# A change to a kernel

A Trainium2 kernel in Tile. Each change is traced through the code before it is run; then its result is given, and at the end why.

## The inputs

From the reference program:

~~~python
D_MODEL = 2048
BATCH = 1
SEQ = 256
DEPTH = 1
MEM_LEN = 256
BRANCH_W = D_MODEL // 2
N_BRANCH = 4
MOBA_HEADS = 8
MOBA_HEAD_DIM = BRANCH_W // MOBA_HEADS
MOBA_BLOCK = 256
MOBA_TOPK = 3
MOBA_Q_CHUNK = 16
CONV_WIDTH = 3
DSA_HEADS = 8
DSA_HEAD_DIM = BRANCH_W // DSA_HEADS
IDX_HEADS = 4
IDX_DIM = 64
DSA_TOPK_MAX = 256
DSA_Q_CHUNK = 64
MEM_HEADS = 4
MEM_HEAD_DIM = BRANCH_W // MEM_HEADS
EPS = 1e-6
SPLIT_SIZES = (BRANCH_W,) * 14 + (IDX_HEADS * IDX_DIM, IDX_DIM, IDX_HEADS) + (D_MODEL,) * N_BRANCH
IN_COLS = 14 * BRANCH_W + IDX_HEADS * IDX_DIM + IDX_DIM + IDX_HEADS + N_BRANCH * D_MODEL
kernel_name = 'hybrid_moba_conv_dsa_memory_gated'
_drawn_inputs = setup_inputs
def setup_inputs(seed: int = 0) -> dict:
    key = jax.random.key(seed)
    ks = jax.random.split(key, 11)
    f32 = jnp.float32
    x = jax.random.normal(ks[0], (BATCH, SEQ, D_MODEL), f32)
    mem = jax.random.normal(ks[1], (BATCH, MEM_LEN, D_MODEL), f32)
    ln_g = 1.0 + 0.02 * jax.random.normal(ks[2], (DEPTH, D_MODEL), f32)
    w_in = jax.random.normal(ks[3], (DEPTH, D_MODEL, IN_COLS), f32) * D_MODEL ** -0.5
    conv_w = jax.random.normal(ks[4], (DEPTH, CONV_WIDTH, BRANCH_W), f32) * CONV_WIDTH ** -0.5
    conv_b = 0.02 * jax.random.normal(ks[5], (DEPTH, BRANCH_W), f32)
    mem_ln_g = 1.0 + 0.02 * jax.random.normal(ks[6], (DEPTH, D_MODEL), f32)
    w_mem_kv = jax.random.normal(ks[7], (DEPTH, D_MODEL, 2 * BRANCH_W), f32) * D_MODEL ** -0.5
    w_branch = jax.random.normal(ks[8], (DEPTH, N_BRANCH, BRANCH_W, D_MODEL), f32) * BRANCH_W ** -0.5
    w_out = jax.random.normal(ks[9], (DEPTH, D_MODEL, D_MODEL), f32) * D_MODEL ** -0.5
    final_g = 1.0 + 0.02 * jax.random.normal(ks[10], (D_MODEL,), f32)
    return {'x': x, 'mem': mem, 'ln_g': ln_g, 'w_in': w_in, 'conv_w': conv_w, 'conv_b': conv_b,
            'mem_ln_g': mem_ln_g, 'w_mem_kv': w_mem_kv, 'w_branch': w_branch, 'w_out': w_out,
            'final_g': final_g}
def setup_inputs(seed=0):
    import zlib
    import numpy as np
    out = dict(_drawn_inputs(seed))
    spreads = {}
    factors = {'ln_g': 3.618, 'conv_b': 34.32, 'mem_ln_g': 24.45, 'final_g': 8.206}
    for name, (base, spread) in spreads.items():
        noise = np.random.default_rng([zlib.crc32(name.encode()), seed]).standard_normal(out[name].shape)
        drawn = base * np.exp(spread * noise) if base else spread * noise
        out[name] = __import__('jax').numpy.asarray(drawn.astype(out[name].dtype))
    for name, factor in factors.items():
        out[name] = (out[name] * factor).astype(out[name].dtype)
    return out
~~~

## The kernel

This version passes the check below.

~~~python
from contextlib import ExitStack
import concourse.bass as bass
import concourse.tile as tile
from concourse import mybir
from concourse.masks import make_identity
from concourse._compat import with_exitstack
F32 = mybir.dt.float32
F32R = mybir.dt.float32r
AF = mybir.ActivationFunctionType
ALU = mybir.AluOpType
AX = mybir.AxisListType
P = 128
T = 256
D = 2048
W = 1024
KC = D // P
NB = 512
EPS = 1e-6
NEG = -1e30
TAKEN = -3e38
A_Q, A_K, A_V, A_G = 0, W, 2 * W, 3 * W
C_B, C_C, C_H, C_G = 4 * W, 5 * W, 6 * W, 7 * W
S_Q, S_K, S_V, S_G = 8 * W, 9 * W, 10 * W, 11 * W
M_Q, M_G = 12 * W, 13 * W
I_ALL = 14 * W
N_IDX = 324
R_0 = 14 * W + N_IDX
BR_A, BR_C, BR_S, BR_M = 0, 1, 2, 3
TOPK = 64
@with_exitstack
def hybrid_kernel(ctx, tc, x, xT, mem, memT, ln_g, mem_ln_g, w_in, conv_w, conv_b, w_mem_kv,
                  w_branch, w_out, final_g, out):
    nc = tc.nc
    PS = bass.MemoryType.PSUM
    const = ctx.enter_context(tc.tile_pool(name="const", bufs=1))
    big = ctx.enter_context(tc.tile_pool(name="big", bufs=1))
    rawp = ctx.enter_context(tc.tile_pool(name="rawp", bufs=3))
    spl = ctx.enter_context(tc.tile_pool(name="spl", bufs=4))
    tmp = ctx.enter_context(tc.tile_pool(name="tmp", bufs=2))
    ps_acc = ctx.enter_context(tc.tile_pool(name="ps_acc", bufs=2, space=PS))
    ps_s = ctx.enter_context(tc.tile_pool(name="ps_s", bufs=2, space=PS))
    ps_1 = ctx.enter_context(tc.tile_pool(name="ps_1", bufs=1, space=PS))
    g_x = const.tile([P, KC], F32, name="g_x")
    g_m = const.tile([P, KC], F32, name="g_m")
    cw = const.tile([P, 3, 8], F32, name="cw")
    cb = const.tile([P, 8], F32, name="cb")
    nc.scalar.dma_start(out=g_x, in_=ln_g)
    nc.gpsimd.dma_start(out=g_m, in_=mem_ln_g)
    nc.gpsimd.dma_start(out=cw, in_=conv_w)
    nc.gpsimd.dma_start(out=cb, in_=conv_b)
    ident = const.tile([P, P], F32, name="ident")
    make_identity(nc, ident)
    mhalf = const.tile([P, 2], F32, name="mhalf")
    nc.gpsimd.memset(mhalf, -0.5)
    mask_a = const.tile([P, 384], F32, name="mask_a")
    nc.gpsimd.memset(mask_a, 0.0)
    nc.gpsimd.affine_select(out=mask_a[:, 0:128], in_=mask_a[:, 0:128], compare_op=ALU.is_ge,
                            fill=NEG, base=0, pattern=[[-1, 128]], channel_multiplier=1)
    nc.gpsimd.affine_select(out=mask_a[:, 128:384], in_=mask_a[:, 128:384], compare_op=ALU.is_ge,
                            fill=NEG, base=128, pattern=[[-1, 256]], channel_multiplier=1)
    def split_weights(src, nk, c, fine=False):
        raw = rawp.tile([P, 4, NB], F32, name="raw", tag="raw")[:, :nk, :c]
        v = src.rearrange("(k p) c -> p k c", p=P)
        step = 1 if fine else nk
        for k in range(0, nk, step):
            nc.sync.dma_start(out=raw[:, k:k + step], in_=v[:, k:k + step])
        parts = []
        for k0 in range(0, nk, 2):
            hi = spl.tile([P, 2, NB], F32R, name="hi", tag="hi")[:, :, :c]
            lo = spl.tile([P, 2, NB], F32R, name="lo", tag="lo")[:, :, :c]
            s = 1 if fine else 2
            for k in range(0, 2, s):
                nc.scalar.copy(out=hi[:, k:k + s], in_=raw[:, k0 + k:k0 + k + s])
                nc.vector.tensor_sub(out=lo[:, k:k + s], in0=raw[:, k0 + k:k0 + k + s],
                                     in1=hi[:, k:k + s].bitcast(F32))
            parts += [(hi[:, k], lo[:, k], k0 + k) for k in range(2)]
        return parts
    def split_tokens(src, g, hi, lo, k0, nk, fine=False):
        raw = rawp.tile([P, 4, NB], F32, name="raw", tag="raw")[:, :nk, :T]
        v = src[k0 * P:(k0 + nk) * P].rearrange("(k p) t -> p k t", p=P)
        step = 1 if fine else nk
        for k in range(0, nk, step):
            nc.sync.dma_start(out=raw[:, k:k + step], in_=v[:, k:k + step])
        for k in range(nk):
            gs = g[:, k0 + k:k0 + k + 1]
            nc.scalar.activation(out=hi[:, k0 + k], in_=raw[:, k], func=AF.Copy, scale=gs)
            nc.vector.scalar_tensor_tensor(out=lo[:, k0 + k], in0=raw[:, k], scalar=gs,
                                           in1=hi[:, k0 + k].bitcast(F32),
                                           op0=ALU.mult, op1=ALU.subtract)
    def split(hi, lo, src):
        nc.scalar.copy(out=hi, in_=src)
        nc.vector.tensor_sub(out=lo, in0=src, in1=hi.bitcast(F32))
    def project_t(src, ah, al, c, nk=KC, hook=None):
        acc = ps_acc.tile([P, 4, T], F32, name="acc", tag="acc")
        for q in range(nk // 4):
            if hook is not None:
                hook(q)
            for hi, lo, k in split_weights(src[q * 512:(q + 1) * 512], 4, c, hook is not None and q == 0):
                k += q * 4
                last = k == nk - 1
                for j, c0 in enumerate(range(0, c, P)):
                    c1 = min(c0 + P, c)
                    o = acc[:c1 - c0, j, :]
                    nc.tensor.matmul(o, lhsT=hi[:, c0:c1], rhs=ah[:, k], start=(k == 0 and j % 2 == 0),
                                     stop=False, skip_group_check=True)
                    nc.tensor.matmul(o, lhsT=hi[:, c0:c1], rhs=al[:, k], start=False,
                                     stop=False, skip_group_check=True)
                    nc.tensor.matmul(o, lhsT=lo[:, c0:c1], rhs=ah[:, k], start=False,
                                     stop=last, skip_group_check=True)
        return acc
    def project(src, ah, al, nk=KC):
        acc = ps_acc.tile([P, 2, NB], F32, name="acc", tag="acc")
        for q in range(nk // 4):
            for hi, lo, k in split_weights(src[q * 512:(q + 1) * 512], 4, NB):
                k += q * 4
                for t in range(2):
                    ts = slice(t * P, (t + 1) * P)
                    nc.tensor.matmul(acc[:, t], lhsT=ah[:, k, ts], rhs=hi, start=(k == 0), stop=False)
                    nc.tensor.matmul(acc[:, t], lhsT=ah[:, k, ts], rhs=lo, start=False, stop=False)
                    nc.tensor.matmul(acc[:, t], lhsT=al[:, k, ts], rhs=hi, start=False, stop=(k == nk - 1))
        return acc
    def inv_rms(src, name):
        ss = const.tile([P, 2], F32, name=name + "_ss")
        for t in range(2):
            raw = rawp.tile([P, D], F32, name="raw", tag="raw")
            nc.sync.dma_start(out=raw, in_=src[t * P:(t + 1) * P])
            nc.scalar.activation(out=raw, in_=raw, func=AF.Square, accum_out=ss[:, t:t + 1])
        col = const.tile([P, 2], F32, name=name + "_col")
        nc.vector.tensor_scalar(ss, ss, 1.0 / D, EPS, op0=ALU.mult, op1=ALU.add)
        nc.gpsimd.tensor_tensor(out=col, in0=ss, in1=mhalf, op=ALU.pow)
        row = const.tile([P, T], F32, name=name + "_row")
        pr = ps_s.tile([P, T], F32, name="pr", tag="s")
        for t in range(2):
            nc.tensor.transpose(pr[:, t * P:(t + 1) * P], col[:, t:t + 1].to_broadcast([P, P]), ident)
        nc.vector.tensor_copy(out=row, in_=pr)
        return col, row
    def rows(r, n):
        return r.unsqueeze(1).to_broadcast([P, n, T])
    x_h = big.tile([P, KC, T], F32R, name="x_h", tag="xh")
    x_l = big.tile([P, KC, T], F32R, name="x_l", tag="xl")
    def w_cols(c0, c=NB):
        return w_in[:, c0:c0 + c]
    stats = {}
    def to_heads(name, c0, hook=None, src=None, ah=None, al=None, row="x"):
        dst = big.tile([P, 8, T], F32, name=name, tag=name)
        for b in range(2):
            s = w_cols(c0 + b * NB) if src is None else src[:, c0 + b * NB:c0 + (b + 1) * NB]
            acc = project_t(s, x_h if ah is None else ah, x_l if al is None else al, NB,
                            hook=hook if b == 0 else None)
            if row not in stats:
                stats[row] = inv_rms(x, "x")
            nc.vector.tensor_mul(dst[:, 4 * b:4 * b + 4], acc, rows(stats[row][1], 4))
        return dst
    def to_gate(c0):
        dst = to_heads("gt", c0)
        for b in range(2):
            s = dst[:, 4 * b:4 * b + 4]
            nc.scalar.activation(out=s, in_=s, func=AF.Silu)
        return dst
    def to_values(c0, src=None, ah=None, al=None, row="x"):
        dst = big.tile([P, 2, W], F32, name="vv", tag="vv")
        for b in range(2):
            s = w_cols(c0 + b * NB) if src is None else src[:, c0 + b * NB:c0 + (b + 1) * NB]
            acc = project(s, x_h if ah is None else ah, x_l if al is None else al)
            for t in range(2):
                nc.vector.tensor_scalar(dst[:, t, b * NB:(b + 1) * NB], acc[:, t],
                                        stats[row][0][:, t:t + 1], None, op0=ALU.mult)
        return dst
    def gate_y(yp, gt, y_h, y_l, c):
        yt = tmp.tile([P, 2, T], F32, name="yt")
        nc.vector.tensor_mul(yt, yp, gt[:, c:c + 2])
        split(y_h[:, c:c + 2], y_l[:, c:c + 2], yt)
    def y_parts():
        return (big.tile([P, 8, T], F32R, name="y_h", tag="yh"),
                big.tile([P, 8, T], F32R, name="y_l", tag="yl"))
    def masked_attention(q, k, v, gt, mask):
        y_h, y_l = y_parts()
        scale = P ** -0.5
        yp = None
        for h in range(8):
            s = ps_s.tile([P, 384], F32, name="s", tag="s")
            nc.tensor.matmul(s[:, 0:128], lhsT=q[:, h, 0:128], rhs=k[:, h, 0:128], start=True, stop=True)
            nc.tensor.matmul(s[:, 128:384], lhsT=q[:, h, 128:256], rhs=k[:, h, :], start=True, stop=True)
            sm = tmp.tile([P, 384], F32, name="sm")
            nc.vector.scalar_tensor_tensor(out=sm, in0=s, scalar=scale, in1=mask, op0=ALU.mult, op1=ALU.add)
            st = tmp.tile([P, 3, 2], F32, name="st")
            pr = tmp.tile([P, 512], F32, name="pr")[:, :384]
            for t, cs in ((0, slice(0, 128)), (1, slice(128, 384))):
                nc.vector.tensor_reduce(out=st[:, 0, t:t + 1], in_=sm[:, cs], axis=AX.X, op=ALU.max, negate=True)
                nc.scalar.activation(out=pr[:, cs], in_=sm[:, cs], func=AF.Exp, bias=st[:, 0, t:t + 1],
                                     accum_out=st[:, 1, t:t + 1])
            nc.vector.reciprocal(st[:, 2], st[:, 1])
            for t, cs in ((0, slice(0, 128)), (1, slice(128, 384))):
                nc.vector.tensor_scalar(pr[:, cs], pr[:, cs], st[:, 2, t:t + 1], None, op0=ALU.mult)
            pp = ps_1.tile([P, 512], F32, name="pp", tag="pp")[:, :384]
            for i in range(3):
                nc.tensor.transpose(pp[:, i * P:(i + 1) * P], pr[:, i * P:(i + 1) * P], ident)
            pt = tmp.tile([P, 512], F32, name="pt")[:, :384]
            nc.scalar.copy(out=pt, in_=pp)
            if h % 2 == 0:
                yp = ps_1.tile([P, 2, T], F32, name="yp", tag="yp")
            hs = slice(h * P, (h + 1) * P)
            nc.tensor.matmul(yp[:, h % 2, :], lhsT=v[:, 0, hs], rhs=pt[:, 0:256], start=True, stop=False,
                             skip_group_check=True)
            nc.tensor.matmul(yp[:, h % 2, 128:256], lhsT=v[:, 1, hs], rhs=pt[:, 256:384], start=False,
                             stop=True, skip_group_check=True)
            if h % 2 == 1:
                gate_y(yp, gt, y_h, y_l, h - 1)
        return y_h, y_l
    def memory_attention(q, k, v, gt):
        y_h, y_l = y_parts()
        scale = 256 ** -0.5
        for h in range(4):
            s = ps_s.tile([P, 2, T], F32, name="s", tag="s")
            for t in range(2):
                for c in range(2):
                    nc.tensor.matmul(s[:, t], lhsT=q[:, 2 * h + c, t * P:(t + 1) * P], rhs=k[:, 2 * h + c],
                                     start=(c == 0), stop=(c == 1))
            st = tmp.tile([P, 3, 2], F32, name="st")
            nc.vector.tensor_reduce(out=st[:, 2], in_=s, axis=AX.X, op=ALU.max, negate=True)
            nc.vector.tensor_scalar(st[:, 0], st[:, 2], scale, None, op0=ALU.mult)
            pr = tmp.tile([P, 512], F32, name="pr").rearrange("p (t m) -> p t m", t=2)
            for t in range(2):
                nc.scalar.activation(out=pr[:, t], in_=s[:, t], func=AF.Exp, bias=st[:, 0, t:t + 1],
                                     scale=scale, accum_out=st[:, 1, t:t + 1])
            nc.vector.reciprocal(st[:, 2], st[:, 1])
            for t in range(2):
                nc.vector.tensor_scalar(pr[:, t], pr[:, t], st[:, 2, t:t + 1], None, op0=ALU.mult)
            pp = ps_1.tile([P, 512], F32, name="pp", tag="pp").rearrange("p (m t) -> p m t", m=2)
            for t in range(2):
                for m in range(2):
                    nc.tensor.transpose(pp[:, m, t * P:(t + 1) * P], pr[:, t, m * P:(m + 1) * P], ident)
            pt = tmp.tile([P, 512], F32, name="pt").rearrange("p (m t) -> p m t", m=2)
            nc.scalar.copy(out=pt, in_=pp)
            yp = ps_1.tile([P, 2, T], F32, name="yp", tag="yp")
            for c in range(2):
                c0 = h * 256 + c * P
                for m in range(2):
                    nc.tensor.matmul(yp[:, c], lhsT=v[:, m, c0:c0 + P], rhs=pt[:, m], start=(m == 0),
                                     stop=(m == 1))
            gate_y(yp, gt, y_h, y_l, 2 * h)
        return y_h, y_l
    def indexer():
        acc = project_t(w_cols(I_ALL, N_IDX), x_h, x_l, N_IDX)
        row = stats["x"][1]
        iq = const.tile([P, 2, T], F32, name="iq")
        nc.vector.tensor_mul(iq, acc[:, 0:2], rows(row, 2))
        ikw = const.tile([68, T], F32, name="ikw")
        nc.vector.tensor_mul(ikw, acc[0:68, 2], row[0:68])
        ikp = const.tile([P, 2, T], F32, name="ikp")
        nc.gpsimd.memset(ikp, 0.0)
        nc.gpsimd.dma_start(out=ikp[0:64, 0], in_=ikw[0:64])
        nc.gpsimd.dma_start(out=ikp[64:128, 1], in_=ikw[0:64])
        wp = ps_1.tile([P, 512], F32, name="pp", tag="pp")
        for t in range(2):
            nc.tensor.transpose(wp[:, t * 68:(t + 1) * 68], ikw[:, t * P:(t + 1) * P], ident[0:68, 0:68])
        wi = const.tile([P, 2, 4], F32, name="wi")
        for t in range(2):
            nc.vector.tensor_scalar(wi[:, t], wp[:, t * 68 + 64:t * 68 + 68], 64 ** -0.5 * 4 ** -0.5, None,
                                    op0=ALU.mult)
        mask = const.tile([P, 384], F32, name="mask_s")
        score = const.tile([P, 384], F32, name="score")
        m8 = const.tile([P, 8], F32, name="m8")
        for j in range(4):
            lg = ps_s.tile([P, 384], F32, name="s", tag="s")
            nc.tensor.matmul(lg[:, 0:128], lhsT=iq[:, j // 2, 0:128], rhs=ikp[:, j % 2, 0:128], start=True, stop=True)
            nc.tensor.matmul(lg[:, 128:384], lhsT=iq[:, j // 2, 128:256], rhs=ikp[:, j % 2], start=True, stop=True)
            rl = tmp.tile([P, 384], F32, name="sm")
            nc.scalar.activation(out=rl, in_=lg, func=AF.Relu)
            for t, cs in ((0, slice(0, 128)), (1, slice(128, 384))):
                w = wi[:, t, j:j + 1]
                if j == 0:
                    nc.vector.tensor_scalar(score[:, cs], rl[:, cs], w, 0.0, op0=ALU.mult, op1=ALU.add)
                else:
                    nc.vector.scalar_tensor_tensor(out=score[:, cs], in0=rl[:, cs], scalar=w, in1=score[:, cs],
                                                   op0=ALU.mult, op1=ALU.add)
        nc.vector.tensor_add(score, score, mask_a)
        for cs in (slice(0, 128), slice(128, 384)):
            for _ in range(TOPK // 8):
                nc.vector.max(out=m8, in_=score[:, cs])
                nc.vector.match_replace(out=score[:, cs], in_to_replace=m8, in_values=score[:, cs], imm_value=TAKEN)
        nc.vector.tensor_scalar(mask, score, -2e38, NEG, op0=ALU.is_gt, op1=ALU.mult)
        nc.vector.tensor_tensor(out=mask, in0=mask, in1=mask_a, op=ALU.min)
        return mask
    state = {"merged": None}
    def gates(b):
        sig = big.tile([P, 4, 2, NB], F32, name="sig", tag="m16b")
        for j in range(4):
            acc = project(w_cols(R_0 + b * D + j * NB), x_h, x_l)
            for t in range(2):
                nc.scalar.activation(out=sig[:, j, t], in_=acc[:, t], func=AF.Sigmoid,
                                     scale=stats["x"][0][:, t:t + 1])
        return sig
    def merge(b, sig, y_h, y_l, after=None):
        first = state["merged"] is None
        if first:
            state["merged"] = big.tile([P, 2, D], F32, name="merged", tag="m16a")
        merged = state["merged"]
        for j in range(4):
            acc = project(w_branch[b][:, j * NB:(j + 1) * NB], y_h, y_l, nk=8)
            dst = merged[:, :, j * NB:(j + 1) * NB]
            if first:
                nc.vector.tensor_mul(dst, acc, sig[:, j])
            else:
                nc.vector.tensor_mul(sig[:, j], acc, sig[:, j])
                nc.vector.tensor_add(dst, dst, sig[:, j])
            if after is not None:
                after(j)
    def load_x(q):
        split_tokens(xT, g_x, x_h, x_l, 4 * q, 4, fine=(q == 0))
    q = to_heads("qt", M_Q, hook=load_x)
    gt = to_gate(M_G)
    m_h = big.tile([P, KC, T], F32R, name="m_h", tag="m16a")
    m_l = big.tile([P, KC, T], F32R, name="m_l", tag="m16b")
    for qq in range(4):
        split_tokens(memT, g_m, m_h, m_l, 4 * qq, 4)
    stats["m"] = inv_rms(mem, "m")
    k = to_heads("kt", 0, src=w_mem_kv, ah=m_h, al=m_l, row="m")
    v = to_values(W, src=w_mem_kv, ah=m_h, al=m_l, row="m")
    y = memory_attention(q, k, v, gt)
    sig = gates(BR_M)
    merge(BR_M, sig, *y)
    mask_s = indexer()
    q = to_heads("qt", S_Q)
    k = to_heads("kt", S_K)
    v = to_values(S_V)
    gt = to_gate(S_G)
    y = masked_attention(q, k, v, gt, mask_s)
    sig = gates(BR_S)
    merge(BR_S, sig, *y)
    q = to_heads("qt", A_Q)
    k = to_heads("kt", A_K)
    v = to_values(A_V)
    gt = to_gate(A_G)
    y = masked_attention(q, k, v, gt, mask_a)
    sig = gates(BR_A)
    merge(BR_A, sig, *y)
    row = stats["x"][1]
    cc = to_heads("qt", C_C)
    u = big.tile([P, 8, T + 2], F32, name="u", tag="kt")
    nc.gpsimd.memset(u[:, :, 0:2], 0.0)
    for b in range(2):
        acc = project_t(w_cols(C_H + b * NB), x_h, x_l, NB)
        us, cs = u[:, 4 * b:4 * b + 4, 2:], cc[:, 4 * b:4 * b + 4]
        nc.vector.tensor_mul(cs, cs, rows(row, 4))
        nc.vector.tensor_mul(us, acc, cs)
    for c in range(8):
        o = cc[:, c]
        nc.vector.tensor_scalar(o, u[:, c, 2:], cw[:, 2, c:c + 1], cb[:, c:c + 1], op0=ALU.mult, op1=ALU.add)
        for i in (1, 0):
            nc.vector.scalar_tensor_tensor(out=o, in0=u[:, c, i:i + T], scalar=cw[:, i, c:c + 1], in1=o,
                                           op0=ALU.mult, op1=ALU.add)
    bt = to_heads("vv", C_B)
    for b in range(2):
        s = slice(4 * b, 4 * b + 4)
        nc.vector.tensor_mul(bt[:, s], bt[:, s], cc[:, s])
    gt = to_gate(C_G)
    y_h, y_l = y_parts()
    for b in range(2):
        s = slice(4 * b, 4 * b + 4)
        nc.vector.tensor_mul(bt[:, s], bt[:, s], gt[:, s])
        split(y_h[:, s], y_l[:, s], bt[:, s])
    sig = gates(BR_C)
    mt_h = big.tile([P, KC, T], F32R, name="mt_h", tag="xh")
    mt_l = big.tile([P, KC, T], F32R, name="mt_l", tag="xl")
    def transposed(j):
        merged = state["merged"]
        for c in range(4 * j, 4 * j + 4, 2):
            pm = ps_s.tile([P, 2, T], F32, name="s", tag="s")
            for i in range(2):
                for t in range(2):
                    nc.tensor.transpose(pm[:, i, t * P:(t + 1) * P],
                                        merged[:, t, (c + i) * P:(c + i + 1) * P], ident)
            split(mt_h[:, c:c + 2], mt_l[:, c:c + 2], pm)
    merge(BR_C, sig, y_h, y_l, after=transposed)
    xr = [big.tile([P, D], F32, name=f"xr{t}", tag=tag) for t, tag in ((0, "qt"), (1, "kt"))]
    fg = big.tile([P, D], F32, name="fg", tag="vv")
    junk = big.tile([P, NB], F32, name="junk", tag="gt")
    for t in range(2):
        nc.gpsimd.dma_start(out=xr[t], in_=x[t * P:(t + 1) * P])
    nc.gpsimd.dma_start(out=fg, in_=final_g.partition_broadcast(P))
    ss = const.tile([P, 2, 4], F32, name="o_ss")
    for n in range(4):
        ns = slice(n * NB, (n + 1) * NB)
        acc = project(w_out[:, ns], mt_h, mt_l)
        for t in range(2):
            nc.vector.tensor_add(xr[t][:, ns], acc[:, t], xr[t][:, ns])
            nc.scalar.activation(out=junk, in_=xr[t][:, ns], func=AF.Square, accum_out=ss[:, t, n:n + 1])
            if n < 3:
                nc.gpsimd.tensor_tensor(out=xr[t][:, ns], in0=xr[t][:, ns], in1=fg[:, ns], op=ALU.mult)
            else:
                nc.vector.tensor_mul(xr[t][:, ns], xr[t][:, ns], fg[:, ns])
    tot = const.tile([P, 2], F32, name="o_tot")
    inv = const.tile([P, 2], F32, name="o_inv")
    for t in range(2):
        nc.vector.tensor_reduce(out=tot[:, t:t + 1], in_=ss[:, t], axis=AX.X, op=ALU.add)
        nc.vector.tensor_scalar(tot[:, t:t + 1], tot[:, t:t + 1], 1.0 / D, EPS, op0=ALU.mult, op1=ALU.add)
        nc.gpsimd.tensor_tensor(out=inv[:, t:t + 1], in0=tot[:, t:t + 1], in1=mhalf[:, 0:1], op=ALU.pow)
        nc.vector.tensor_scalar(xr[t][:, :W], xr[t][:, :W], inv[:, t:t + 1], None, op0=ALU.mult)
        nc.sync.dma_start(out=out[t * P:(t + 1) * P, :W], in_=xr[t][:, :W])
        nc.scalar.activation(out=xr[t][:, W:], in_=xr[t][:, W:], func=AF.Copy, scale=inv[:, t:t + 1])
        nc.scalar.dma_start(out=out[t * P:(t + 1) * P, W:], in_=xr[t][:, W:])
def kernel(x, mem, ln_g, w_in, conv_w, conv_b, mem_ln_g, w_mem_kv, w_branch, w_out, final_g):
    import numpy as np
    import concourse.bacc as bacc
    from concourse.bass_utils import run_bass_kernel_spmd
    def columns(v):
        return v.reshape(-1, P).T
    arrays = {
        "x": x[0], "xT": x[0].T, "mem": mem[0], "memT": mem[0].T,
        "ln_g": columns(ln_g[0]), "mem_ln_g": columns(mem_ln_g[0]),
        "w_in": w_in[0],
        "conv_w": conv_w[0].reshape(3, 8, P).transpose(2, 0, 1), "conv_b": columns(conv_b[0]),
        "w_mem_kv": w_mem_kv[0], "w_branch": w_branch[0], "w_out": w_out[0], "final_g": final_g,
    }
    arrays = {f"in_{n}": np.ascontiguousarray(a) for n, a in arrays.items()}
    nc = bacc.Bacc("TRN2", target_bir_lowering=False, num_devices=1)
    args = [nc.dram_tensor(n, a.shape, mybir.dt.from_np(a.dtype), kind="ExternalInput").ap()
            for n, a in arrays.items()]
    args.append(nc.dram_tensor("out_0", (T, D), F32, kind="ExternalOutput").ap())
    with tile.TileContext(nc) as tc:
        hybrid_kernel(tc, *args)
    r = run_bass_kernel_spmd(nc, [arrays], core_ids=[0])
    return r.results[0]["out_0"].reshape(x.shape)
~~~

## The check

Each version is built for the chip and then run in the instruction-level simulator with its race detector on. The run must end, and the outputs must be finite and agree with the reference within bounds. A version can fail by a data race, a semaphore race, a deadlock, NaN or inf, wrong values, a read of memory that it has not written, or a refusal by the build. The simulator fills memory that was never written with NaN and refuses most reads of bytes that still belong to an earlier tile. Tile gives a tile its slot at its first write; tiles of one tag take their slots in the order in which the code first writes them, while other ready work may be reordered; a deadlock over slots is found when the kernel is built.

## Change 1, to the kernel above

~~~diff
--- before.py
+++ after.py
@@ -44,7 +44,7 @@
     g_m = const.tile([P, KC], F32, name="g_m")
     cw = const.tile([P, 3, 8], F32, name="cw")
     cb = const.tile([P, 8], F32, name="cb")
-    nc.scalar.dma_start(out=g_x, in_=ln_g)
+    nc.gpsimd.dma_start(out=g_x, in_=ln_g)
     nc.gpsimd.dma_start(out=g_m, in_=mem_ln_g)
     nc.gpsimd.dma_start(out=cw, in_=conv_w)
     nc.gpsimd.dma_start(out=cb, in_=conv_b)
@@ -58,66 +58,66 @@
                             fill=NEG, base=0, pattern=[[-1, 128]], channel_multiplier=1)
     nc.gpsimd.affine_select(out=mask_a[:, 128:384], in_=mask_a[:, 128:384], compare_op=ALU.is_ge,
                             fill=NEG, base=128, pattern=[[-1, 256]], channel_multiplier=1)
-    def split_weights(src, nk, c, fine=False):
-        raw = rawp.tile([P, 4, NB], F32, name="raw", tag="raw")[:, :nk, :c]
-        v = src.rearrange("(k p) c -> p k c", p=P)
-        step = 1 if fine else nk
-        for k in range(0, nk, step):
-            nc.sync.dma_start(out=raw[:, k:k + step], in_=v[:, k:k + step])
-        parts = []
-        for k0 in range(0, nk, 2):
-            hi = spl.tile([P, 2, NB], F32R, name="hi", tag="hi")[:, :, :c]
-            lo = spl.tile([P, 2, NB], F32R, name="lo", tag="lo")[:, :, :c]
-            s = 1 if fine else 2
-            for k in range(0, 2, s):
-                nc.scalar.copy(out=hi[:, k:k + s], in_=raw[:, k0 + k:k0 + k + s])
-                nc.vector.tensor_sub(out=lo[:, k:k + s], in0=raw[:, k0 + k:k0 + k + s],
-                                     in1=hi[:, k:k + s].bitcast(F32))
-            parts += [(hi[:, k], lo[:, k], k0 + k) for k in range(2)]
-        return parts
-    def split_tokens(src, g, hi, lo, k0, nk, fine=False):
-        raw = rawp.tile([P, 4, NB], F32, name="raw", tag="raw")[:, :nk, :T]
-        v = src[k0 * P:(k0 + nk) * P].rearrange("(k p) t -> p k t", p=P)
-        step = 1 if fine else nk
-        for k in range(0, nk, step):
-            nc.sync.dma_start(out=raw[:, k:k + step], in_=v[:, k:k + step])
-        for k in range(nk):
-            gs = g[:, k0 + k:k0 + k + 1]
-            nc.scalar.activation(out=hi[:, k0 + k], in_=raw[:, k], func=AF.Copy, scale=gs)
-            nc.vector.scalar_tensor_tensor(out=lo[:, k0 + k], in0=raw[:, k], scalar=gs,
-                                           in1=hi[:, k0 + k].bitcast(F32),
-                                           op0=ALU.mult, op1=ALU.subtract)
     def split(hi, lo, src):
         nc.scalar.copy(out=hi, in_=src)
         nc.vector.tensor_sub(out=lo, in0=src, in1=hi.bitcast(F32))
-    def project_t(src, ah, al, c, nk=KC, hook=None):
-        acc = ps_acc.tile([P, 4, T], F32, name="acc", tag="acc")
-        for q in range(nk // 4):
-            if hook is not None:
-                hook(q)
-            for hi, lo, k in split_weights(src[q * 512:(q + 1) * 512], 4, c, hook is not None and q == 0):
-                k += q * 4
-                last = k == nk - 1
-                for j, c0 in enumerate(range(0, c, P)):
-                    c1 = min(c0 + P, c)
-                    o = acc[:c1 - c0, j, :]
-                    nc.tensor.matmul(o, lhsT=hi[:, c0:c1], rhs=ah[:, k], start=(k == 0 and j % 2 == 0),
-                                     stop=False, skip_group_check=True)
-                    nc.tensor.matmul(o, lhsT=hi[:, c0:c1], rhs=al[:, k], start=False,
-                                     stop=False, skip_group_check=True)
-                    nc.tensor.matmul(o, lhsT=lo[:, c0:c1], rhs=ah[:, k], start=False,
-                                     stop=last, skip_group_check=True)
+    def raw_tile(c):
+        return rawp.tile([P, 4 * NB], F32, name="raw", tag="raw").rearrange("p (k c) -> p k c", c=c)
+    def rows_of(src):
+        return src.rearrange("(k p) c -> p k c", p=P)
+    def split_weights(src, c, w, fine=None):
+        v = rows_of(src)
+        nk = v.shape[1]
+        per, half = 4 * NB // w, 2 * NB // w
+        for k0 in range(0, nk, per):
+            raw = raw_tile(w)[:, :, :c]
+            if fine is None or k0 > 0:
+                nc.sync.dma_start(out=raw, in_=v[:, k0:k0 + per])
+            for h0 in range(0, per, half):
+                hi, lo = (spl.tile([P, 2 * NB], F32R, name=n, tag=n).rearrange("p (k c) -> p k c", c=w)[:, :, :c]
+                          for n in ("hi", "lo"))
+                if fine is None or k0 > 0:
+                    split(hi, lo, raw[:, h0:h0 + half])
+                for k in range(half):
+                    kk = k0 + h0 + k
+                    if fine is not None:
+                        fine(kk)
+                        if k0 == 0:
+                            nc.sync.dma_start(out=raw[:, h0 + k], in_=v[:, kk])
+                            split(hi[:, k], lo[:, k], raw[:, h0 + k])
+                    yield hi[:, k], lo[:, k], kk
+    def split_tokens(raw, k, g, dst):
+        gs = g[:, k:k + 1]
+        nc.scalar.activation(out=dst[:, 0], in_=raw, func=AF.Copy, scale=gs)
+        nc.vector.scalar_tensor_tensor(out=dst[:, 1], in0=raw, scalar=gs, in1=dst[:, 0].bitcast(F32),
+                                       op0=ALU.mult, op1=ALU.subtract)
+    def project_t(src, act, c=256, fine=None):
+        acc = ps_acc.tile([P, 2, 2, T], F32, name="acc", tag="acc")
+        nk = src.shape[0] // P
+        for hi, lo, k in split_weights(src, c, 256, fine):
+            for j, c0 in enumerate(range(0, c, P)):
+                c1 = min(c0 + P, c)
+                nc.tensor.matmul(acc[:c1 - c0, j], lhsT=hi[:, c0:c1], rhs=act(k), start=(k == 0), stop=False)
+                nc.tensor.matmul(acc[:c1 - c0, j, 1], lhsT=lo[:, c0:c1], rhs=act(k)[:, 0], start=False,
+                                 stop=(k == nk - 1))
         return acc
-    def project(src, ah, al, nk=KC):
+    def sum_t(dst, acc, n=2, rows=P):
+        low = tmp.tile([P, 2, T], F32, name="low")
+        nc.scalar.copy(out=low[:rows, :n], in_=acc[:rows, :n, 1])
+        nc.vector.tensor_add(dst, acc[:rows, :n, 0], low[:rows, :n])
+    def project(src, act, c=NB, t_outer=False):
         acc = ps_acc.tile([P, 2, NB], F32, name="acc", tag="acc")
-        for q in range(nk // 4):
-            for hi, lo, k in split_weights(src[q * 512:(q + 1) * 512], 4, NB):
-                k += q * 4
-                for t in range(2):
-                    ts = slice(t * P, (t + 1) * P)
-                    nc.tensor.matmul(acc[:, t], lhsT=ah[:, k, ts], rhs=hi, start=(k == 0), stop=False)
-                    nc.tensor.matmul(acc[:, t], lhsT=ah[:, k, ts], rhs=lo, start=False, stop=False)
-                    nc.tensor.matmul(acc[:, t], lhsT=al[:, k, ts], rhs=hi, start=False, stop=(k == nk - 1))
+        nk = src.shape[0] // P
+        parts = split_weights(src, c, c)
+        for todo in ([(p, t) for p in list(parts)] for t in range(2)) if t_outer else \
+                    ([(p, t) for t in range(2)] for p in parts):
+            for (hi, lo, k), t in todo:
+                ts = slice(t * P, (t + 1) * P)
+                ah, al = act(k)[:, 0, ts], act(k)[:, 1, ts]
+                o = acc[:, t, :c]
+                nc.tensor.matmul(o, lhsT=ah, rhs=hi, start=(k == 0), stop=False)
+                nc.tensor.matmul(o, lhsT=ah, rhs=lo, start=False, stop=False)
+                nc.tensor.matmul(o, lhsT=al, rhs=hi, start=False, stop=(k == nk - 1))
         return acc
     def inv_rms(src, name):
         ss = const.tile([P, 2], F32, name=name + "_ss")
@@ -136,45 +136,43 @@
         return col, row
     def rows(r, n):
         return r.unsqueeze(1).to_broadcast([P, n, T])
-    x_h = big.tile([P, KC, T], F32R, name="x_h", tag="xh")
-    x_l = big.tile([P, KC, T], F32R, name="x_l", tag="xl")
+    x_hl = big.tile([P, KC, 2, T], F32R, name="x_hl", tag="xhl")
+    def x_act(k):
+        return x_hl[:, k]
     def w_cols(c0, c=NB):
         return w_in[:, c0:c0 + c]
-    stats = {}
-    def to_heads(name, c0, hook=None, src=None, ah=None, al=None, row="x"):
+    def to_heads(name, src, c0, act, row, hook=None):
         dst = big.tile([P, 8, T], F32, name=name, tag=name)
-        for b in range(2):
-            s = w_cols(c0 + b * NB) if src is None else src[:, c0 + b * NB:c0 + (b + 1) * NB]
-            acc = project_t(s, x_h if ah is None else ah, x_l if al is None else al, NB,
-                            hook=hook if b == 0 else None)
-            if row not in stats:
-                stats[row] = inv_rms(x, "x")
-            nc.vector.tensor_mul(dst[:, 4 * b:4 * b + 4], acc, rows(stats[row][1], 4))
+        for b in range(4):
+            acc = project_t(src[:, c0 + b * 256:c0 + (b + 1) * 256], act)
+            if hook is not None:
+                hook(b)
+            d = dst[:, 2 * b:2 * b + 2]
+            sum_t(d, acc)
+            nc.vector.tensor_mul(d, d, rows(row, 2))
         return dst
-    def to_gate(c0):
-        dst = to_heads("gt", c0)
+    def to_gate(c0, hook=None):
+        dst = to_heads("gt", w_in, c0, x_act, x_row, hook)
         for b in range(2):
             s = dst[:, 4 * b:4 * b + 4]
             nc.scalar.activation(out=s, in_=s, func=AF.Silu)
         return dst
-    def to_values(c0, src=None, ah=None, al=None, row="x"):
+    def to_values(src, c0, act, col):
         dst = big.tile([P, 2, W], F32, name="vv", tag="vv")
         for b in range(2):
-            s = w_cols(c0 + b * NB) if src is None else src[:, c0 + b * NB:c0 + (b + 1) * NB]
-            acc = project(s, x_h if ah is None else ah, x_l if al is None else al)
-            for t in range(2):
-                nc.vector.tensor_scalar(dst[:, t, b * NB:(b + 1) * NB], acc[:, t],
-                                        stats[row][0][:, t:t + 1], None, op0=ALU.mult)
+            acc = project(src[:, c0 + b * NB:c0 + (b + 1) * NB], act)
+            for t in range(2):
+                nc.vector.tensor_scalar(dst[:, t, b * NB:(b + 1) * NB], acc[:, t], col[:, t:t + 1], None,
+                                        op0=ALU.mult)
         return dst
-    def gate_y(yp, gt, y_h, y_l, c):
+    def gate_y(yp, gt, y, c):
         yt = tmp.tile([P, 2, T], F32, name="yt")
         nc.vector.tensor_mul(yt, yp, gt[:, c:c + 2])
-        split(y_h[:, c:c + 2], y_l[:, c:c + 2], yt)
+        split(y[:, c:c + 2, 0], y[:, c:c + 2, 1], yt)
     def y_parts():
-        return (big.tile([P, 8, T], F32R, name="y_h", tag="yh"),
-                big.tile([P, 8, T], F32R, name="y_l", tag="yl"))
+        return big.tile([P, 8, 2, T], F32R, name="y", tag="y")
     def masked_attention(q, k, v, gt, mask):
-        y_h, y_l = y_parts()
+        y = y_parts()
         scale = P ** -0.5
         yp = None
         for h in range(8):
@@ -205,10 +203,10 @@
             nc.tensor.matmul(yp[:, h % 2, 128:256], lhsT=v[:, 1, hs], rhs=pt[:, 256:384], start=False,
                              stop=True, skip_group_check=True)
             if h % 2 == 1:
-                gate_y(yp, gt, y_h, y_l, h - 1)
-        return y_h, y_l
+                gate_y(yp, gt, y, h - 1)
+        return y
     def memory_attention(q, k, v, gt):
-        y_h, y_l = y_parts()
+        y = y_parts()
         scale = 256 ** -0.5
         for h in range(4):
             s = ps_s.tile([P, 2, T], F32, name="s", tag="s")
@@ -238,15 +236,18 @@
                 for m in range(2):
                     nc.tensor.matmul(yp[:, c], lhsT=v[:, m, c0:c0 + P], rhs=pt[:, m], start=(m == 0),
                                      stop=(m == 1))
-            gate_y(yp, gt, y_h, y_l, 2 * h)
-        return y_h, y_l
+            gate_y(yp, gt, y, 2 * h)
+        return y
     def indexer():
-        acc = project_t(w_cols(I_ALL, N_IDX), x_h, x_l, N_IDX)
-        row = stats["x"][1]
+        acc = project_t(w_cols(I_ALL, 256), x_act)
         iq = const.tile([P, 2, T], F32, name="iq")
-        nc.vector.tensor_mul(iq, acc[:, 0:2], rows(row, 2))
-        ikw = const.tile([68, T], F32, name="ikw")
-        nc.vector.tensor_mul(ikw, acc[0:68, 2], row[0:68])
+        sum_t(iq, acc)
+        nc.vector.tensor_mul(iq, iq, rows(x_row, 2))
+        acc = project_t(w_cols(I_ALL + 256, 68), x_act, c=68)
+        ikw = const.tile([68, 1, T], F32, name="ikw")
+        sum_t(ikw, acc, n=1, rows=68)
+        ikw = ikw[:, 0]
+        nc.vector.tensor_mul(ikw, ikw, x_row[0:68])
         ikp = const.tile([P, 2, T], F32, name="ikp")
         nc.gpsimd.memset(ikp, 0.0)
         nc.gpsimd.dma_start(out=ikp[0:64, 0], in_=ikw[0:64])
@@ -286,18 +287,17 @@
     def gates(b):
         sig = big.tile([P, 4, 2, NB], F32, name="sig", tag="m16b")
         for j in range(4):
-            acc = project(w_cols(R_0 + b * D + j * NB), x_h, x_l)
-            for t in range(2):
-                nc.scalar.activation(out=sig[:, j, t], in_=acc[:, t], func=AF.Sigmoid,
-                                     scale=stats["x"][0][:, t:t + 1])
+            acc = project(w_cols(R_0 + b * D + j * NB), x_act)
+            for t in range(2):
+                nc.scalar.activation(out=sig[:, j, t], in_=acc[:, t], func=AF.Sigmoid, scale=x_col[:, t:t + 1])
         return sig
-    def merge(b, sig, y_h, y_l, after=None):
+    def merge(b, sig, y, after=None):
         first = state["merged"] is None
         if first:
             state["merged"] = big.tile([P, 2, D], F32, name="merged", tag="m16a")
         merged = state["merged"]
         for j in range(4):
-            acc = project(w_branch[b][:, j * NB:(j + 1) * NB], y_h, y_l, nk=8)
+            acc = project(w_branch[b][:, j * NB:(j + 1) * NB], lambda k: y[:, k])
             dst = merged[:, :, j * NB:(j + 1) * NB]
             if first:
                 nc.vector.tensor_mul(dst, acc, sig[:, j])
@@ -306,63 +306,83 @@
                 nc.vector.tensor_add(dst, dst, sig[:, j])
             if after is not None:
                 after(j)
-    def load_x(q):
-        split_tokens(xT, g_x, x_h, x_l, 4 * q, 4, fine=(q == 0))
-    q = to_heads("qt", M_Q, hook=load_x)
-    gt = to_gate(M_G)
-    m_h = big.tile([P, KC, T], F32R, name="m_h", tag="m16a")
-    m_l = big.tile([P, KC, T], F32R, name="m_l", tag="m16b")
-    for qq in range(4):
-        split_tokens(memT, g_m, m_h, m_l, 4 * qq, 4)
-    stats["m"] = inv_rms(mem, "m")
-    k = to_heads("kt", 0, src=w_mem_kv, ah=m_h, al=m_l, row="m")
-    v = to_values(W, src=w_mem_kv, ah=m_h, al=m_l, row="m")
+    xT_v, memT_v = rows_of(xT), rows_of(memT)
+    xraw = {}
+    def load_x(k):
+        if k % 8 == 0:
+            xraw["t"] = raw_tile(T)
+        if k < 8:
+            nc.sync.dma_start(out=xraw["t"][:, k], in_=xT_v[:, k])
+        elif k == 8:
+            nc.sync.dma_start(out=xraw["t"], in_=xT_v[:, 8:16])
+        split_tokens(xraw["t"][:, k % 8], k, g_x, x_hl[:, k])
+    q = big.tile([P, 8, T], F32, name="qt", tag="qt")
+    for b in range(4):
+        acc = project_t(w_cols(M_Q + b * 256, 256), x_act, fine=load_x if b == 0 else None)
+        sum_t(q[:, 2 * b:2 * b + 2], acc)
+    x_col, x_row = inv_rms(x, "x")
+    nc.vector.tensor_mul(q, q, rows(x_row, 8))
+    m_hl = [big.tile([P, 8, 2, T], F32R, name=n, tag=n) for n in ("m16a", "m16b")]
+    stats = {}
+    def load_mem(b):
+        if b in (0, 1):
+            raw = raw_tile(T)
+            nc.sync.dma_start(out=raw, in_=memT_v[:, 8 * b:8 * b + 8])
+            for k in range(8):
+                split_tokens(raw[:, k], 8 * b + k, g_m, m_hl[b][:, k])
+        if b == 2:
+            stats["m"] = inv_rms(mem, "m")
+    def m_act(k):
+        return m_hl[k // 8][:, k % 8]
+    gt = to_gate(M_G, load_mem)
+    m_col, m_row = stats["m"]
+    k = to_heads("kt", w_mem_kv, 0, m_act, m_row)
+    v = to_values(w_mem_kv, W, m_act, m_col)
     y = memory_attention(q, k, v, gt)
     sig = gates(BR_M)
-    merge(BR_M, sig, *y)
+    merge(BR_M, sig, y)
     mask_s = indexer()
-    q = to_heads("qt", S_Q)
-    k = to_heads("kt", S_K)
-    v = to_values(S_V)
+    q = to_heads("qt", w_in, S_Q, x_act, x_row)
+    k = to_heads("kt", w_in, S_K, x_act, x_row)
+    v = to_values(w_in, S_V, x_act, x_col)
     gt = to_gate(S_G)
     y = masked_attention(q, k, v, gt, mask_s)
     sig = gates(BR_S)
-    merge(BR_S, sig, *y)
-    q = to_heads("qt", A_Q)
-    k = to_heads("kt", A_K)
-    v = to_values(A_V)
+    merge(BR_S, sig, y)
+    q = to_heads("qt", w_in, A_Q, x_act, x_row)
+    k = to_heads("kt", w_in, A_K, x_act, x_row)
+    v = to_values(w_in, A_V, x_act, x_col)
     gt = to_gate(A_G)
     y = masked_attention(q, k, v, gt, mask_a)
     sig = gates(BR_A)
-    merge(BR_A, sig, *y)
-    row = stats["x"][1]
-    cc = to_heads("qt", C_C)
+    merge(BR_A, sig, y)
+    cc = to_heads("qt", w_in, C_C, x_act, x_row)
     u = big.tile([P, 8, T + 2], F32, name="u", tag="kt")
     nc.gpsimd.memset(u[:, :, 0:2], 0.0)
-    for b in range(2):
-        acc = project_t(w_cols(C_H + b * NB), x_h, x_l, NB)
-        us, cs = u[:, 4 * b:4 * b + 4, 2:], cc[:, 4 * b:4 * b + 4]
-        nc.vector.tensor_mul(cs, cs, rows(row, 4))
-        nc.vector.tensor_mul(us, acc, cs)
+    for b in range(4):
+        acc = project_t(w_cols(C_H + b * 256, 256), x_act)
+        us, cs = u[:, 2 * b:2 * b + 2, 2:], cc[:, 2 * b:2 * b + 2]
+        sum_t(us, acc)
+        nc.vector.tensor_mul(cs, cs, rows(x_row, 2))
+        nc.vector.tensor_mul(us, us, cs)
     for c in range(8):
         o = cc[:, c]
         nc.vector.tensor_scalar(o, u[:, c, 2:], cw[:, 2, c:c + 1], cb[:, c:c + 1], op0=ALU.mult, op1=ALU.add)
         for i in (1, 0):
             nc.vector.scalar_tensor_tensor(out=o, in0=u[:, c, i:i + T], scalar=cw[:, i, c:c + 1], in1=o,
                                            op0=ALU.mult, op1=ALU.add)
-    bt = to_heads("vv", C_B)
+    bt = to_heads("vv", w_in, C_B, x_act, x_row)
     for b in range(2):
         s = slice(4 * b, 4 * b + 4)
         nc.vector.tensor_mul(bt[:, s], bt[:, s], cc[:, s])
     gt = to_gate(C_G)
-    y_h, y_l = y_parts()
+    y = y_parts()
     for b in range(2):
         s = slice(4 * b, 4 * b + 4)
         nc.vector.tensor_mul(bt[:, s], bt[:, s], gt[:, s])
-        split(y_h[:, s], y_l[:, s], bt[:, s])
+        split(y[:, s, 0], y[:, s, 1], bt[:, s])
     sig = gates(BR_C)
-    mt_h = big.tile([P, KC, T], F32R, name="mt_h", tag="xh")
-    mt_l = big.tile([P, KC, T], F32R, name="mt_l", tag="xl")
+    mt = big.tile([P, KC, 2, T], F32R, name="mt", tag="xhl")
     def transposed(j):
         merged = state["merged"]
         for c in range(4 * j, 4 * j + 4, 2):
@@ -371,35 +391,39 @@
                 for t in range(2):
                     nc.tensor.transpose(pm[:, i, t * P:(t + 1) * P],
                                         merged[:, t, (c + i) * P:(c + i + 1) * P], ident)
-            split(mt_h[:, c:c + 2], mt_l[:, c:c + 2], pm)
-    merge(BR_C, sig, y_h, y_l, after=transposed)
+            split(mt[:, c:c + 2, 0], mt[:, c:c + 2, 1], pm)
+    merge(BR_C, sig, y, after=transposed)
     xr = [big.tile([P, D], F32, name=f"xr{t}", tag=tag) for t, tag in ((0, "qt"), (1, "kt"))]
     fg = big.tile([P, D], F32, name="fg", tag="vv")
-    junk = big.tile([P, NB], F32, name="junk", tag="gt")
+    junk = big.tile([P, 2, NB], F32, name="junk", tag="gt")
     for t in range(2):
         nc.gpsimd.dma_start(out=xr[t], in_=x[t * P:(t + 1) * P])
     nc.gpsimd.dma_start(out=fg, in_=final_g.partition_broadcast(P))
-    ss = const.tile([P, 2, 4], F32, name="o_ss")
-    for n in range(4):
-        ns = slice(n * NB, (n + 1) * NB)
-        acc = project(w_out[:, ns], mt_h, mt_l)
+    blocks = [(0, NB), (NB, NB), (2 * NB, NB), (3 * NB, 256), (3 * NB + 256, 256)]
+    last = len(blocks) - 1
+    ss = const.tile([P, 2, last + 1], F32, name="o_ss")
+    pre = const.tile([P, 2], F32, name="o_pre")
+    var = const.tile([P, 2], F32, name="o_var")
+    inv = const.tile([P, 2], F32, name="o_inv")
+    for n, (c0, c) in enumerate(blocks):
+        ns = slice(c0, c0 + c)
+        acc = project(w_out[:, ns], lambda k: mt[:, k], c, t_outer=(n == last))
         for t in range(2):
-            nc.vector.tensor_add(xr[t][:, ns], acc[:, t], xr[t][:, ns])
-            nc.scalar.activation(out=junk, in_=xr[t][:, ns], func=AF.Square, accum_out=ss[:, t, n:n + 1])
-            if n < 3:
-                nc.gpsimd.tensor_tensor(out=xr[t][:, ns], in0=xr[t][:, ns], in1=fg[:, ns], op=ALU.mult)
-            else:
-                nc.vector.tensor_mul(xr[t][:, ns], xr[t][:, ns], fg[:, ns])
-    tot = const.tile([P, 2], F32, name="o_tot")
-    inv = const.tile([P, 2], F32, name="o_inv")
-    for t in range(2):
-        nc.vector.tensor_reduce(out=tot[:, t:t + 1], in_=ss[:, t], axis=AX.X, op=ALU.add)
-        nc.vector.tensor_scalar(tot[:, t:t + 1], tot[:, t:t + 1], 1.0 / D, EPS, op0=ALU.mult, op1=ALU.add)
-        nc.gpsimd.tensor_tensor(out=inv[:, t:t + 1], in0=tot[:, t:t + 1], in1=mhalf[:, 0:1], op=ALU.pow)
-        nc.vector.tensor_scalar(xr[t][:, :W], xr[t][:, :W], inv[:, t:t + 1], None, op0=ALU.mult)
-        nc.sync.dma_start(out=out[t * P:(t + 1) * P, :W], in_=xr[t][:, :W])
-        nc.scalar.activation(out=xr[t][:, W:], in_=xr[t][:, W:], func=AF.Copy, scale=inv[:, t:t + 1])
-        nc.scalar.dma_start(out=out[t * P:(t + 1) * P, W:], in_=xr[t][:, W:])
+            o = xr[t][:, ns]
+            nc.vector.tensor_add(o, acc[:, t, :c], o)
+            nc.scalar.activation(out=junk[:, t, :c], in_=o, func=AF.Square, accum_out=ss[:, t, n:n + 1])
+            nc.vector.tensor_mul(o, o, fg[:, ns])
+            if n == last - 1:
+                nc.vector.tensor_reduce(out=pre[:, t:t + 1], in_=ss[:, t, :last], axis=AX.X, op=ALU.add)
+                nc.vector.tensor_scalar(pre[:, t:t + 1], pre[:, t:t + 1], 1.0 / D, EPS, op0=ALU.mult, op1=ALU.add)
+            if n == last:
+                nc.vector.tensor_scalar(var[:, t:t + 1], ss[:, t, n:], 1.0 / D, pre[:, t:t + 1], op0=ALU.mult,
+                                        op1=ALU.add)
+                nc.gpsimd.tensor_tensor(out=inv[:, t:t + 1], in0=var[:, t:t + 1], in1=mhalf[:, 0:1], op=ALU.pow)
+                nc.vector.tensor_scalar(xr[t][:, :W], xr[t][:, :W], inv[:, t:t + 1], None, op0=ALU.mult)
+                nc.sync.dma_start(out=out[t * P:(t + 1) * P, :W], in_=xr[t][:, :W])
+                nc.scalar.activation(out=xr[t][:, W:], in_=xr[t][:, W:], func=AF.Copy, scale=inv[:, t:t + 1])
+                nc.scalar.dma_start(out=out[t * P:(t + 1) * P, W:], in_=xr[t][:, W:])
 def kernel(x, mem, ln_g, w_in, conv_w, conv_b, mem_ln_g, w_mem_kv, w_branch, w_out, final_g):
     import numpy as np
     import concourse.bacc as bacc
~~~

### Trace

1. Hunks in order.
   - `g_x` load moves to the gpsimd queue.
   - `split_weights` becomes a generator over `raw_tile` (tag raw, 3 slots) and hi/lo (4 slots each); `split_tokens` now works on one k.
   - `project_t` uses acc `[P,2,2,T]`; `sum_t` adds tmp tile `low`; `project` gains `c` and `t_outer`.
   - `x_hl` replaces x_h/x_l (tag xhl). `y` is merged under tag y, and `mt` goes under xhl.
   - `to_heads` runs four blocks of 256 columns. `to_gate` takes a hook.
   - `indexer` projects twice (256 and 68 columns).
   - `m_hl` is two tiles under m16a/m16b, with `load_x`/`load_mem` as loaders.
   - The conv loop runs in four blocks.
   - The tail has five output blocks, the last two of 256 columns, with `pre`, `var`, `inv`, and `junk` `[P,2,NB]` under gt.

2. The `g_x` load: same bytes, same tile, first read in `split_tokens`. Tile tracks the dependency. Plain copies are allowed from GpSimd.

3. SBUF space. big: xhl 32 KiB, y 16, m16a 16, m16b 16, qt 8, gt 8, vv 8, kt 8256 B, in all 114752 B. rawp 24576. spl 32768. tmp: (1536+24+2048+2048+2048+2048) x 2 = 19504. const is about 12.7 KB. The sum is about 204300 B against about 212992 B. It fits by more than 8 KB. PSUM: ps_acc 2 x 2 banks, ps_s 2 x 1, ps_1 two tags x 1, giving 8 banks.

4. `project_t` arithmetic. acc `[P,2,2,T]` is 4096 B, so each j owns one 2 KiB bank. The first matmul at k=0 writes all 512 columns of bank j with start, giving hi*ah in half 0 and hi*al in half 1. The second adds lo*ah to half 1 with start=False. At k=7 and k=15 both accumulate where the bits are set. No second start reaches bank j, since j=0 and j=1 are separate banks. For c=68, `range(0,68,128)` gives j=0 and 68 rows. `sum_t` reads rows 0..67 there, all written. Could the stop on half 1 alone matter? The Trainium skill's PSUM page says the last flag has no observable effect on hardware; what the group check makes of it is not printed.

5. `sum_t` operands: `low` is copied by ScalarE from PSUM, and `tensor_add` takes one PSUM input and one SBUF input. The page's limit of one PSUM tensor input for VectorE is kept. The local name `rows` shadows the function only inside `sum_t`, where it is an integer.

6. First pass with `fine=load_x`. w=256, so per=8, half=4, nk=16. At k0=0 the DMA and bulk split are skipped. kk=0: `load_x(0)` takes a raw slot with its first write, then the weight raw is written at `raw[:, 0]` and split into `hi[:, 0]`. kk=7 ends both 8-row tiles. k0=8: the weight raw takes slot 3. Then `load_x(8)` needs a fourth raw slot, which waits for the first token tile, whose last reader is `split_tokens` at k=7. That reader depends on nothing later. x_hl[:, k] is written before the matmul that uses act(k). This closes.

7. `load_mem` inside `to_gate`: hooks b=0 and b=1 fill m_hl[0] and m_hl[1], 8 k each, through one raw tile apiece; b=2 sets stats["m"]; b=3 does nothing. `m_act(15)` reads m_hl[1][:, 7], written. m16b is next taken by `sig` after `to_values` finishes reading, and m16a by `merged` later still. No cycle shows.

8. `indexer`: `iq` is written by `sum_t` and then scaled. `ikw` is `[68,1,T]`, sliced to `[68,T]` before its multiply. Transposes and DMAs see the scaled value. The conv loop writes `us` by `sum_t` and multiplies by `cs`, already scaled twice by the row factor, which covers the normalisation of both factors as before.

9. `project` with t_outer False: `([(p, t) for t in range(2)] for p in parts)` draws one p at a time and pairs it with t=0 and t=1. Each bank t gets start at k=0 and stop at k=15 (k=7 for w_branch). Complete.

10. `project` with t_outer True, the block (1792, 256). The line is `([(p, t) for p in list(parts)] for t in range(2))`, and `parts = split_weights(src, c, c)`. Does each t see all 16 parts? `split_weights` contains `yield`, so `parts` is a one-pass generator. In the outer generator expression only `range(2)` is evaluated once; `list(parts)` belongs to the inner list and is evaluated anew for each t.
    - t=0: `list(parts)` yields 16 entries. Four hi and four lo tiles are written (k0=0,8; h0=0,4), exactly the four slots of each tag, so no slot cycle. 48 matmuls write `acc[:, 0, :256]`.
    - t=1: `parts` is exhausted, `list(parts)` is `[]`, the todo list is empty, and no matmul writes `acc[:, 1, :256]`.

11. Who writes the second bank of that acc tile before its reader? The only writers of acc in `project` are the three matmuls with `o = acc[:, t, :c]`, and with t=1 none is issued. The tail then runs `nc.vector.tensor_add(o, acc[:, t, :c], o)` for t=1, n=4. It reads 256 columns of a bank this tile never wrote. The tag "acc" rotates over two slots; both were filled by earlier acc tiles, e.g. block n=2 had both banks written. Those bytes still belong to the earlier tile.

12. Remaining tail: `junk[:, t, :c]` is only scratch. `pre` is formed at n=3 from ss[:, t, :4], all four written; `var` takes ss[:, t, 4:] of width 1 plus a pointer scalar. Legal. Every block of 2048 columns is covered by 3 x 512 + 2 x 256.

13. Weighing: the exhausted generator is certain on every schedule and leaves token rows 128..255 of the last 256 columns without a product. The access itself is refused by the simulator before values are compared. The group-flag question of step 4 is only possible. The forecast is a read of bytes that still hold another tile's data.

Verdict before the run: it reads memory that it has not written, or goes out of bounds (chance of passing: 3 in 100).

### Result

The version read memory that it had not written, or went out of bounds.

~~~text
RuntimeError: Attempt to read data for psum tensor acc_10478 (id: 164) accessed memory that's potentially conflicting with
  - acc_10208 (line 109, id: 162)
~~~

## Trying a fix

Step 10 found this, and step 11 the stale read. `acc_10478` (id 164) fits the n=4 block, and `acc_10208` (id 162) fits n=2, two allocations earlier in tag "acc". The weight parts must be listed once, only under `t_outer`, so that both values of t see them.

~~~diff
--- before.py
+++ after.py
@@ -110,4 +110,6 @@
         nk = src.shape[0] // P
         parts = split_weights(src, c, c)
+        if t_outer:
+            parts = list(parts)
         for todo in ([(p, t) for p in list(parts)] for t in range(2)) if t_outer else \
                     ([(p, t) for t in range(2)] for p in parts):
~~~

Both passes now draw the same 16 parts, so 48 matmuls write each bank, with start at k=0 and stop at k=15. The list holds four hi and four lo tiles, exactly the slots of each tag, and two raw tiles of three; their writes were already drawn before. Other calls keep the lazy generator, whose 512-column form would need eight tiles if listed. The remaining risk is a later fault or wrong values in the t=1 tail. Chance of passing: 91 in 100.

The patched version passed the check.

The run confirms that the unwritten read is gone and that the outputs are within bounds; the patched version was not run on a chip. The patch cures the fault, adds no wait elsewhere and keeps the `t_outer` order. No other printed caller walks the parts twice. The forecast says the 512-column form "would need eight tiles if listed": that is eight of each tag with 16 parts, but four with the 8 parts of `w_branch`.

## Why change 1 failed

The deciding rule is Python's one-pass generator, read from the code: `list(parts)` stands inside the inner list, so it is evaluated anew for each t, and a generator already walked gives nothing. Before the change, `split_weights` returned a list, and `project` walked it once with t innermost.

By the code, a chip would add the old block's sums for tokens 128 to 255, spoiling their last 256 columns and, through `ss` and `inv`, their scale.

The trace in hindsight. Step 10 decided it, and step 11 followed it to the `tensor_add` read; both hold. Step 4 left open what the group check makes of `stop` on half a bank; the patched version keeps those lines and passes, so the check accepts them. Step 11's example of n=2 fits the two-slot rotation and the message's ids; the message itself gives tile names, ids and a line, not the block. Harm from the stale bank on a chip was not run.

To carry over. When a function that returned a list becomes a generator, check every caller that walks the result more than once, and evaluate each nested comprehension by hand to see which part is computed anew on each outer trip.
